# A change to a kernel

A Trainium2 kernel in raw Bass. Each change is traced through the code before it is run; then its result is given, and at the end why.

## The inputs

From the reference program:

~~~python
D_MODEL = 1024
BATCH = 1
SEQ = 1024
DEPTH = 1
N_MEM = 256
HEAD_DIM = 64
BLOCK = 128
WINDOW = 128
WIN_HEADS = 4
WIN_KV_HEADS = 2
DIFF_HEADS = 4
DIFF_QK_DIM = 64
DIFF_V_DIM = 2 * DIFF_QK_DIM
RWKV_HEADS = 4
RWKV_HEAD = 64
W_LORA = 64
A_LORA = 64
G_LORA = 128
X_HEADS = 4
X_HEAD_DIM = 128
D_FF = -(-8 * D_MODEL // (3 * 256)) * 256
RMS_EPS = 1e-6
GN_EPS = 64e-5
WIN_WIDTH = WIN_HEADS * HEAD_DIM
DIFF_WIDTH = DIFF_HEADS * DIFF_V_DIM
RWKV_WIDTH = RWKV_HEADS * RWKV_HEAD
MIX_WIDTH = WIN_WIDTH + DIFF_WIDTH + RWKV_WIDTH
RWKV_IN = 3 * RWKV_WIDTH + W_LORA + A_LORA + G_LORA
IN_SIZES = (WIN_WIDTH, WIN_KV_HEADS * HEAD_DIM, WIN_KV_HEADS * HEAD_DIM,
            2 * DIFF_HEADS * DIFF_QK_DIM, 2 * DIFF_HEADS * DIFF_QK_DIM, DIFF_WIDTH, RWKV_IN)
IN_WIDTH = sum(IN_SIZES)
RWKV_SIZES = (RWKV_WIDTH, RWKV_WIDTH, RWKV_WIDTH, W_LORA, A_LORA, G_LORA)
kernel_name = 'hybrid_parallel_heads_bidir_encoder'
f32 = jnp.float32
~~~

The reference program's inputs, by name, type and shape:

~~~text
x: float32 [1, 1024, 1024]
mem: float32 [1, 256, 1024]
norm_mix: float32 [1, 1024]
w_in: float32 [1, 1024, 3072]
win_sink: float32 [1, 4]
diff_lq1: float32 [1, 64]
diff_lk1: float32 [1, 64]
diff_lq2: float32 [1, 64]
diff_lk2: float32 [1, 64]
diff_subln: float32 [1, 128]
rwkv_conv: float32 [1, 3, 1024]
rwkv_w0: float32 [1, 2, 256]
rwkv_w_up: float32 [1, 2, 64, 256]
rwkv_a0: float32 [1, 2, 256]
rwkv_a_up: float32 [1, 2, 64, 256]
rwkv_g_up: float32 [1, 128, 256]
rwkv_k_k: float32 [1, 256]
rwkv_k_a: float32 [1, 256]
rwkv_r_k: float32 [1, 4, 64]
rwkv_ln_g: float32 [1, 256]
rwkv_ln_b: float32 [1, 256]
w_out: float32 [1, 1024, 1024]
norm_cross: float32 [1, 1024]
norm_mem: float32 [1024]
x_wq: float32 [1, 1024, 512]
x_wkv: float32 [1, 1024, 1024]
x_wo: float32 [1, 512, 1024]
norm_ffn: float32 [1, 1024]
ffn_w_gu: float32 [1, 1024, 5632]
ffn_w_down: float32 [1, 2816, 1024]
norm_final: float32 [1024]
~~~

## The kernel

This version passes the check below. Parts that the changes do not touch are left out, as marked.

~~~python
import math
from contextlib import ExitStack
import concourse.bass as bass
from concourse import mybir
F32 = mybir.dt.float32
F32R = mybir.dt.float32r
ALU = mybir.AluOpType
ACT = mybir.ActivationFunctionType
AX_X = mybir.AxisListType.X
P = 128
D = 1024
T = 1024
NT = T // P
KD = D // P
MEM = 256
# ... lines 16 to 18 left out
PK = 2
# ... lines 20 to 23 left out
C = 64
# ... lines 25 to 29 left out
C_ID = 0
# ... lines 31 to 37 left out
def build(nc, io):
    out = io["out"]
    ctx = ExitStack()
    with ctx:
        base = 16512
        def at(name, kib, shape, dt=F32):
            return nc.alloc_sbuf_tensor_at(name, [P] + list(shape), dt, offset=base + int(kib * 1024))
# ... lines 45 to 49 left out
        CN = at("CN", 30, [C_LEN])
        WA = at("WA", 35.25, [2, 256])
        GU = at("GU", 37.25, [256])
        BC = at("BC", 38.25, [1024])
        SM = at("SM", 42.25, [432])
        HH = at("HH", 44, [KD, T], F32R)
        HL = at("HL", 76, [KD, T], F32R)
        MIX = at("MIX", 108, [8, T])
        BQ = at("BQ", 140, [4, T])
        BK = at("BK", 156, [4, T])
# ... lines 60 to 62 left out
        XN = at("XN", 196, [2, D])
        E_ = at("E_", 124, [4, T])
        TAB = at("TAB", 188, [1920])
        AT_ = at("AT_", 195.5, [T])
        OB = at("OB", 199.5, [2, NT, 128])
# ... lines 68 to 80 stand in the diff
        VT = at("VT", 92, [NT, 2, 2, 64])
        KS = at("KS", 100, [2, T])
        KR = at("KR", 140, [2, 2, NCH, C])
        BKt = at("BKt", 156, [2, 2, NCH, C])
        S1_ = at("S1_", 172, [2, T])
        S2_ = at("S2_", 180, [2, T])
        S3_ = at("S3_", 188, [2, T])
        YF = at("YF", 172, [NT, 2, 2, 64])
        G1 = at("G1", 172, [4, 2, 2, 2, C])
        LT = at("LT", 180, [8, C])
        QQ = at("QQ", 182, [2, 8, C])
# ... lines 92 to 98 left out
        DD = at("DD", 202.25, [32])
        HT = at("HT", 202.5, [32])
        SCM = at("SCM", 196, [T])
        FO = at("FO", 180, [2, D])
        X = at("X", 140, [NT, D])
        AH = at("AH", 108, [4, T], F32R)
        AL = at("AL", 124, [4, T], F32R)
        XN2 = at("XN2", 172, [2, D])
        QC = at("QC", 180, [4, T])
        KM = at("KM", 196, [4, MEM])
        VM = at("VM", 200, [2, 512])
        GBM = at("GBM", 116, [D])
        GBC = at("GBC", 120, [D])
# ... lines 112 to 119 stand in the diff
        def sem(name):
            return ctx.enter_context(nc.semaphore(name))
        ID = CN[:, C_ID:C_ID + 128]
        ONES = CN[:, C_ONES:C_ONES + 128]
        I64 = CN[:, C_I64:C_I64 + 64]
        LNG, LNB, SUB, SINK = BC[:, 0:256], BC[:, 256:512], BC[:, 512:640], BC[:, 640:644]
        LQ = [BC[:, 648 + 64 * i:712 + 64 * i] for i in range(4)]
        VR = BC[0:38, 904:1024]
        SS, RS = SM[:, 0:8], SM[:, 8:16]
        LAM = SM[:, 16:20]
        MM, NM, LL = SM[:, 20:24], SM[:, 24:28], SM[:, 28:32]
        PT = SM[:, 32:70]
        RB = SM[:, 72:80]
        CO = SM[:, 80:96]
        HS, HR = SM[:, 96:104], SM[:, 104:112]
# ... lines 135 to 142 stand in the diff
        BS, BR = SM[:, 304:312], SM[:, 312:320]
        NMD, MD, LD = SM[:, 320:324], SM[:, 324:328], SM[:, 328:332]
        VROWS = XN[0:38, 0, 0:128]
        PTC_CONV, PTC_W0, PTC_A0, PTC_KK, PTC_KA, PTC_RK = 0, 24, 28, 32, 34, 36
        def col(i):
            return PT[:, i:i + 1]
        raw_full = [sem(f"raw_full{i}") for i in range(NRAW)]
        w_hi, w_lo, w_used = sem("w_hi"), sem("w_lo"), sem("w_used")
        consts_in, vecs_in, tab_in = sem("consts_in"), sem("vecs_in"), sem("tab_in")
        vec_t, vec_c = sem("vec_t"), sem("vec_c")
        dve_chain, act_chain, pool_chain = sem("dve_chain"), sem("act_chain"), sem("pool_chain")
# ... lines 154 to 156 left out
        def slab(w, c0, rows=D):
            return [(w, r, c0) for r in range(0, rows, PK * P)]
# ... lines 159 to 176 left out
        class Norm:
            def __init__(self, name, n):
                self.n = n
                self.full = [sem(f"{name}_full0"), sem(f"{name}_full1")]
                self.std, self.xn, self.tr, self.hi, self.lo = (sem(f"{name}_{k}") for k in ("std", "xn", "tr", "hi", "lo"))
        n1, nm, n2, n3 = Norm("n1", NT), Norm("nm", 2), Norm("n2", NT), Norm("n3", NT)
        gain_in = {k: sem(f"gain_{k}") for k in ("mix", "mem", "cross", "ffn", "final")}
        job_evac = sem("job_evac")
        NJ = len(proj_cols)
        jobs2 = ([("wout", i) for i in range(4)] + [("wkv", i) for i in range(4)] + [("wq", i) for i in range(2)]
                 + [("wo", i) for i in range(4)])
        job2_act, job2_dve = sem("job2_act"), sem("job2_dve")
        end2, e = [], 4 * NJ
        for kind, _ in jobs2:
# ... lines 191 to 195 left out
        for kind, _ in jobs2:
# ... lines 197 to 200 left out
                n_dve += 1
                evac_of.append((job2_dve, n_dve))
        qk_done, s_read, nm_done, exp_done = sem("qk_done"), sem("s_read"), sem("nm_done"), sem("exp_done")
        comb_done, tr_done, at_evac, pv_done, o_evac = (sem(k) for k in ("comb_done", "tr_done", "at_evac", "pv_done", "o_evac"))
# ... lines 205 to 212 stand in the diff
        g_pe, g_act, g_dve, g_pool = sem("g_pe"), sem("g_act"), sem("g_dve"), sem("g_pool")
        c_mm, c_z, y_mm, y_add = sem("c_mm"), sem("c_z"), sem("y_mm"), sem("y_add")
        p_s, p_mm, p_std, p_bon, p_g, p_y, p_tr, p_mix = (sem(k) for k in ("p_s", "p_mm", "p_std", "p_bon", "p_g", "p_y", "p_tr", "p_mix"))
        mix_hi, mix_lo, x_in = sem("mix_hi"), sem("mix_lo"), sem("x_in")
        c_qk, c_max, c_exp, c_p, c_tr, c_pt, c_pv, c_hi, c_lo = (
            sem(k) for k in ("c_qk", "c_max", "c_exp", "c_p", "c_tr", "c_pt", "c_pv", "c_hi", "c_lo"))
        f_silu, f_mul, f_hi, f_lo, f_add = (sem(k) for k in ("f_silu", "f_mul", "f_hi", "f_lo", "f_add"))
        l_std, l_o, out_done = sem("l_std"), sem("l_o"), [sem("out_done0"), sem("out_done1")]
# ... lines 221 to 224 left out
        def _(sp):
# ... lines 226 to 233 left out
            sp.dma_start(GB[:, :], io["norm_mix"][0:1, :].broadcast_to([P, D])).then_inc(gain_in["mix"], 16)
# ... lines 235 to 267 left out
        def _(pool):
            chain = [0]
            def link(ins):
                chain[0] += 1
                ins.then_inc(pool_chain, 1)
                pool.wait_ge(pool_chain, chain[0])
# ... lines 274 to 291 left out
            def lo(p):
                pool.wait_ge(w_hi, p + 1)
                pool.tensor_tensor(WL[:, p % NW], RAW[:, p % NRAW], WH[:, p % NW].bitcast(F32), ALU.subtract).then_inc(w_lo, 1)
# ... lines 295 to 299 left out
            pool.wait_ge(job_evac, 24)
# ... lines 301 to 303 left out
            for h in range(4):
                if h >= 2:
                    pool.wait_ge(qk_done, 16 * (h - 1))
                for c in range(2):
                    same, other = slice(64 * c, 64 * c + 64), slice(64 - 64 * c, 128 - 64 * c)
                    ins = stage(KST[same, h % 2, c, :], KST[other, h % 2, c, :], BK[same, h, :])
                ins.then_inc(k_staged, 1)
                for g in range(4):
# ... lines 312 to 314 left out
                    for c in range(2):
                        same, other = slice(64 * c, 64 * c + 64), slice(64 - 64 * c, 128 - 64 * c)
                        src = BQ[same, h, 2 * P * g:2 * P * (g + 1)]
                        link(stage(QST[same, n % 2, 0, c, :], QST[same, n % 2, 1, c, :], src))
                        for part in range(2):
                            ins = pool.tensor_copy(QST[other, n % 2, part, c, :], QST[same, n % 2, part, c, :].bitcast(F32))
                    ins.then_inc(q_staged, 1)
            for p in range(24, 4 * NJ):
                lo(p)
            pool.wait_ge(w_used, 4 * NJ)
            pool.dma_start(WB_[:, :, :], io["win_bias"].rearrange("p (h k) -> p h k", h=4)).then_inc(wb_in, 16)
            pool.memset(CIN[:, :, 0:1], 0.0)
            pool.memset(CIN[:, :, T + 1:T + 2], 0.0).then_inc(pads, 1)
            for p in range(4 * NJ, 4 * NJ + NRAW):
# ... lines 329 to 335 stand in the diff
                    pool.wait_ge(g_dve, G_DVE * NB)
                link(pool.memset(SCM[:, :], 1.0))
                pool.memset(SCM[:, 0:T:C], 0.0).then_inc(r_scm, 1)
                for b in range(NB):
# ... lines 340 to 344 left out
                    link(pool.tensor_tensor(QT0[:, :].rearrange("p (a b) k -> p a b k", b=2), abt,
                                            CN[:, C_LT[d]:C_LT[d] + 64].unsqueeze(1).unsqueeze(1).broadcast_to([P, 4, 2, 64]), ALU.mult))
                    pool.tensor_tensor(QQ[:, 1], QT0[:, :], I64.unsqueeze(1).broadcast_to([P, 8, 64]), ALU.subtract).then_inc(g_pool, 1)
                    for l, s in enumerate(LEVELS):
# ... lines 349 to 351 left out
                        pool.tensor_tensor(LT[:, :].rearrange("p (a b) k -> p a b k", b=2), abt,
                                           CN[:, m0:m0 + 64].unsqueeze(1).unsqueeze(1).broadcast_to([P, 4, 2, 64]), ALU.mult).then_inc(g_pool, 1)
# ... lines 354 to 356 left out
        def _(act):
            chain = [0]
            done_hi = [0]
            def link(ins):
                chain[0] += 1
                ins.then_inc(act_chain, 1)
                act.wait_ge(act_chain, chain[0])
            def hi(upto):
                while done_hi[0] < min(upto, len(pieces)):
# ... lines 366 to 370 left out
                    act.activation(WH[:, p % NW], RAW[:, p % NRAW], ACT.Copy).then_inc(w_hi, 1)
                    done_hi[0] += 1
            def norm(nn, src, junk, S, hdst, wait_src, width=P, dim=D):
                def stat(tt):
# ... lines 375 to 378 left out
                    act.activation(S[:, tt:tt + 1], S[:, tt:tt + 1], ACT.Sqrt, bias=RMS_EPS, scale=1.0 / dim).then_inc(nn.std, 1)
                stat(0)
                for tt in range(nn.n):
                    if tt + 1 < nn.n:
                        stat(tt + 1)
                    for b in range(2):
                        act.wait_ge(nn.tr, 2 * tt + b + 1)
                        act.activation(hdst(tt, b), PS[:, 2 * (tt % 4) + b, :].rearrange("p (k t) -> p k t", k=4), ACT.Copy).then_inc(nn.hi, 1)
# ... lines 387 to 390 left out
            def evac_proj(j):
                c0 = proj_cols[j]
                act.wait_ge(w_used, 4 * (j + 1))
                bank = [PS[:, 4 * (j % 2) + i, :] for i in range(4)]
                for i in range(4):
                    ct, half = i // 2, i % 2
                    t0 = half * 512
                    if BQ0 <= c0 < BK0:
                        k = (c0 - BQ0) // P + ct
                        act.activation(BQ[:, k, t0:t0 + 512], bank[i], ACT.Copy, scale=0.125).then_inc(job_evac, 1)
                    elif BK0 <= c0 < BV0:
                        k = (c0 - BK0) // P + ct
                        act.activation(BK[:, k, t0:t0 + 512], bank[i], ACT.Copy).then_inc(job_evac, 1)
                    elif BV0 <= c0 < CI0:
                        act.activation(BV[:, 2 * i:2 * i + 2, c0 - BV0:c0 - BV0 + PW], bank[i].rearrange("p (t c) -> p t c", t=2),
                                       ACT.Copy).then_inc(job_evac, 1)
                    elif c0 >= CI0:
# ... lines 408 to 420 stand in the diff
            for j in range(6):
                hi(min(4 * j + 10, 24))
                evac_proj(j)
            act.wait_ge(lam_s, 1)
            act.activation(LAM[:, 0:2], LAM[:, 0:2], ACT.Exp).then_inc(lam_e, 1)
            def d_exp(u):
                for i, c in enumerate((1, 0)):
# ... lines 428 to 432 left out
                    act.activation(e, e, ACT.Exp, bias=NMD[:, n % 4:n % 4 + 1], accum_out=LD[:, n % 4:n % 4 + 1]).then_inc(exp_done, 1)
# ... lines 434 to 437 left out
            def d_std(h):
                act.wait_ge(hs_done, h + 1)
                act.activation(HS, HS, ACT.Sqrt, bias=RMS_EPS, scale=1.0 / 128).then_inc(hstd, 1)
            def d_evac(h):
                for b in range(2):
                    act.wait_ge(ht_done, 2 * h + b + 1)
                    act.activation(MIX[:, h, b * 512:b * 512 + 512], PS[:, 7, :], ACT.Copy).then_inc(hm_evac, 1)
            d_exp(0)
            d_exp(1)
            for u in range(32):
                h, qb = u // 8, u % 8
                for b in range(2):
# ... lines 450 to 452 left out
                    act.activation(AT_[:, b * 512:b * 512 + 512], PS[:, 4 + b, :], ACT.Copy).then_inc(at_evac, 1)
# ... lines 454 to 458 left out
                act.activation(OB[:, h % 2, qb, :], PS[:, 6, 0:128], ACT.Copy, scale=CO[:, 4 * (u % 2):4 * (u % 2) + 1]).then_inc(o_evac, 1)
# ... lines 460 to 466 left out
            d_std(3)
            d_evac(3)
            act.wait_ge(qk_done, 64)
            for j in range(6, NJ):
# ... lines 471 to 491 stand in the diff
                act.activation(VT[:, tt].rearrange("p b a k -> p a b k"),
                               PS[:, tt // 2, 256 * (tt % 2):256 * (tt % 2) + 256].rearrange("p (a b k) -> p a b k", a=2, b=2),
                               ACT.Copy).then_inc(r_vte, 1)
            act.wait_ge(r_sq, 1)
# ... lines 496 to 500 left out
            for d in range(2):
# ... lines 502 to 504 left out
                for ct in range(2):
                    act.activation(S1_[:, ct, :].rearrange("p (b c) -> p b c", c=512), PS[:, 2 * ct:2 * ct + 2, :], ACT.Sigmoid, bias=col(PTC_W0 + 2 * d + ct))
                for ct in range(2):
                    a = act.activation(S3_[:, ct, :].rearrange("p (b c) -> p b c", c=512), PS[:, 4 + 2 * ct:6 + 2 * ct, :], ACT.Sigmoid, bias=col(PTC_A0 + 2 * d + ct))
# ... lines 509 to 516 left out
                act.activation(EH[:, :], HT[:, :], ACT.Exp).then_inc(r_exp, 1)
                for b in range(NB):
# ... lines 519 to 521 left out
                    act.activation(RH[:, :, 0, :], PS[:, 6, :].rearrange("p (u k) -> p u k", k=C), ACT.Copy).then_inc(g_act, 1)
                    act.activation(BT[:, :, :], PS[:, 7, :].rearrange("p (u k) -> p u k", k=C), ACT.Copy).then_inc(g_act, 1)
                    act.wait_ge(g_pe, pe0 + 4)
                    act.activation(KT[:, :, :], PS[:, 0, :].rearrange("p (u k) -> p u k", k=C), ACT.Copy).then_inc(g_act, 1)
                    act.wait_ge(g_pe, pe0 + 5)
                    act.activation(RH[:, :, 1, :], PS[:, 1, :].rearrange("p (u k) -> p u k", k=C), ACT.Copy).then_inc(g_act, 1)
# ... lines 528 to 542 left out
            act.activation(BON, PS[:, 2, 0:32], ACT.Copy).then_inc(p_bon, 1)
            for ct in range(2):
                for half in range(2):
                    act.wait_ge(p_tr, 2 * ct + half + 1)
                    act.activation(MIX[:, 6 + ct, half * 512:half * 512 + 512], PS[:, 2 * ct + half, :], ACT.Copy).then_inc(p_mix, 1)
            for k in range(8):
# ... lines 549 to 553 left out
                act.activation(HH[:, k, :], MIX[:, src, :], ACT.Copy).then_inc(mix_hi, 1)
# ... lines 555 to 560 left out
            def evac2(j):
                kind, i = jobs2[j]
                bank = 4 * (j % 2)
                act.wait_ge(w_used, end2[j])
                if kind == "wkv" and i < 2:
                    act.activation(KM[:, 2 * i:2 * i + 2, :], PS[:, bank, :].rearrange("p (c t) -> p c t", c=2), ACT.Copy).then_inc(job2_act, 1)
                elif kind == "wkv":
                    act.activation(VM[:, :, (i - 2) * PW:(i - 1) * PW], PS[:, bank, :].rearrange("p (t c) -> p t c", t=2), ACT.Copy).then_inc(job2_act, 1)
                elif kind == "wq":
                    act.activation(QC[:, 2 * i:2 * i + 2, :].rearrange("p k (b c) -> p (k b) c", c=512), PS[:, bank:bank + 4, :], ACT.Copy).then_inc(job2_act, 1)
            p0 = 4 * NJ
# ... lines 572 to 575 left out
            norm(n2, lambda tt: X[:, tt], lambda tt: XN2[:, tt % 2], AS,
                 lambda tt, b: HH[:, 4 * b:4 * b + 4, tt * P:(tt + 1) * P],
                 lambda tt: act.wait_ge(job2_dve, 4))
            for j in (8, 9):
# ... lines 580 to 597 stand in the diff
            norm(n3, lambda tt: X[:, tt], lambda tt: XN2[:, tt % 2], BS,
                 lambda tt, b: HH[:, 4 * b:4 * b + 4, tt * P:(tt + 1) * P],
                 lambda tt: act.wait_ge(job2_dve, 8))
            for i in range(FF_ITERS + 1):
                q0 = ff0(i)
                if i < FF_ITERS:
# ... lines 604 to 612 left out
                    for k in range(4):
                        act.wait_ge(f_mul, 4 * i + k + 1)
                        act.activation(AH[:, 2 * (i % 2) + k // 2, 512 * (k % 2):512 * (k % 2) + 512],
                                       FU[:, k // 2, 512 * (k % 2):512 * (k % 2) + 512], ACT.Copy).then_inc(f_hi, 1)
                hi(q0 + 16)
            for tt in range(NT):
# ... lines 619 to 624 left out
                act.activation(FS[:, tt:tt + 1], FS[:, tt:tt + 1], ACT.Sqrt, bias=RMS_EPS, scale=1.0 / D).then_inc(l_std, 1)
        @block.vector
        def _(dve):
            chain = [0]
            def link(ins):
                chain[0] += 1
                ins.then_inc(dve_chain, 1)
                dve.wait_ge(dve_chain, chain[0])
            TT, TS, STT = dve.tensor_tensor, dve.tensor_scalar, dve.scalar_tensor_tensor
            def norm(nn, src, dst, S, R, gb, gain, hdst, ldst):
                def scale(tt):
# ... lines 636 to 666 left out
            def d_max(u):
# ... lines 668 to 670 left out
                for i, c in enumerate((1, 0)):
# ... lines 672 to 677 left out
                    t0 = 896 - P * qb
                    ins = dve.tensor_tensor_reduce(E_[:, n % 4, :].rearrange("p (b c) -> p b c", c=512), PS[:, 2 * c:2 * c + 2, :],
                                                   TAB[:, t0:t0 + T].rearrange("p (b c) -> p b c", c=512), 1.0, -3.0e38, ALU.add, ALU.max,
                                                   MD[:, n % 4:n % 4 + 1])
                    ins.then_inc(s_read, 1)
                    dve.wait_ge(s_read, 2 * u + i + 1)
                    TS(NMD[:, n % 4:n % 4 + 1], MD[:, n % 4:n % 4 + 1], -1.0, None, ALU.mult).then_inc(nm_done, 1)
            def d_sums(h):
                dve.wait_ge(sq_done, h + 1)
                dve.tensor_reduce(HS, BQ[:, h, :].rearrange("p (t c) -> p t c", t=NT), AX_X, ALU.add).then_inc(hs_done, 1)
            def d_scale(h):
# ... lines 689 to 692 left out
                link(TS(o, o, 1.0 - LAM_INIT, None, ALU.mult))
                TT(BQ[:, h, :].rearrange("p (t c) -> p t c", t=NT), o, SUB.unsqueeze(1).broadcast_to([P, NT, 128]), ALU.mult).then_inc(hn_done, 1)
            d_max(0)
            d_max(1)
            for u in range(32):
# ... lines 698 to 702 left out
                link(dve.reciprocal(CO[:, k:k + 2], LD[:, e0:e0 + 2]))
                link(TS(CO[:, k + 2:k + 3], LD[:, e0:e0 + 1], CO[:, k + 1:k + 2], LAM[:, 2:3], ALU.mult, ALU.mult))
                STT(E_[:, e0, :], E_[:, e1, :], CO[:, k + 2:k + 3], E_[:, e0, :], ALU.mult, ALU.add).then_inc(comb_done, 1)
                if u + 2 < 32:
                    d_max(u + 2)
                if u % 8 == 1 and u > 8:
                    d_sums(u // 8 - 1)
                if u % 8 == 3 and u > 8:
# ... lines 711 to 738 stand in the diff
                link(TS(CV[:, c, :], CIN[:, c, 0:T], col(PTC_CONV + c), None, ALU.mult))
                link(STT(CV[:, c, :], CIN[:, c, 1:T + 1], col(PTC_CONV + 8 + c), CV[:, c, :], ALU.mult, ALU.add))
                ins = STT(CV[:, c, :], CIN[:, c, 2:T + 2], col(PTC_CONV + 16 + c), CV[:, c, :], ALU.mult, ALU.add)
            ins.then_inc(r_conv, 1)
            dve.wait_ge(r_conv, 1)
            for ct in range(2):
                ins = TS(KK[:, ct, :], CV[:, 2 + ct, :], col(PTC_KK + ct), None, ALU.mult)
            ins.then_inc(r_sq, 1)
            dve.wait_ge(r_std, 1)
            link(TS(S2_[:, :, :], S2_[:, :, :], 1e-12, None, ALU.max))
            link(dve.reciprocal(S2_[:, :, :], S2_[:, :, :]))
# ... lines 750 to 754 left out
            for d in range(2):
# ... lines 756 to 758 left out
                for ct in range(2):
                    ins = dve.tensor_tensor_scan(S2_[:, ct, :], SCM[:, :], S1_[:, ct, :], 0.0, ALU.mult, ALU.add)
# ... lines 761 to 763 left out
                TT(S1_[:, :, :], S2_[:, :, :], S1_[:, :, :], ALU.subtract).then_inc(r_c, 1)
                dve.wait_ge(r_exp, d + 1)
                for ct in range(2):
                    ins = TS(S2_[:, ct, :], S3_[:, ct, :], -1.0, col(PTC_KA + ct), ALU.add, ALU.mult)
# ... lines 768 to 782 left out
                for b in range(NB):
# ... lines 784 to 786 left out
                    for k in range(4):
                        ins = TT(G1[:, k].rearrange("p a b c k -> p (a b) (c k)"), PS[:, k, :].rearrange("p (a c) -> p a c", c=128),
# ... lines 789 to 792 left out
                    for hp in range(2):
                        for t in range(2):
                            ins = TT(QQ[:, 0, 4 * t + 2 * hp:4 * t + 2 * hp + 2, :], PS[:, 4 + hp, 128 * t:128 * t + 128].rearrange("p (a k) -> p a k", k=C),
# ... lines 796 to 828 left out
                for i in range(1, NCH - 1):
                    dve.wait_ge(c_mm, 14 * d + i)
                    for ct in range(2):
                        ins = STT(KR[:, 0, ct, order[i + 1], :], PS[:, 0, 64 * ct:64 * ct + 64], DD[:, 16 * ct + order[i]:16 * ct + order[i] + 1],
# ... lines 833 to 846 left out
            TT(y32, y32, GM.unsqueeze(2).broadcast_to([P, 32, C]), ALU.subtract).then_inc(p_s, 1)
            dve.wait_ge(p_std, 1)
            dve.tensor_reduce(GV, S2_[:, :, :].rearrange("p a (c k) -> p (a c) k", k=C), AX_X, ALU.add).then_inc(p_s, 1)
# ... lines 850 to 859 left out
            for hp in range(2):
                ins = TT(YF[:, :, :, hp, :], gate[:, :, hp], YY[:, :, hp], ALU.mult)
            ins.then_inc(p_y, 1)
            dve.wait_ge(p_tr, 4)
            for k in range(8):
                src = (4, 5, 0, 1, 2, 3, 6, 7)[k]
                dve.wait_ge(mix_hi, k + 1)
                TT(HL[:, k, :], MIX[:, src, :], HH[:, k, :].bitcast(F32), ALU.subtract).then_inc(mix_lo, 1)
            mt = "p a (k t) -> p (a k) t"
            norm(nm, lambda tt: MX[:, tt], lambda tt: XN2[:, tt], MS, MR, GBM[:, :], "mem",
                 lambda tt, b: AH[:, :, :].rearrange(mt, k=4)[:, 4 * b:4 * b + 4, tt * P:(tt + 1) * P],
                 lambda tt, b: AL[:, :, :].rearrange(mt, k=4)[:, 4 * b:4 * b + 4, tt * P:(tt + 1) * P])
            def add_x(j, i):
                dve.wait_ge(w_used, end2[j])
                for k in range(4):
                    xs = X[:, 2 * k:2 * k + 2, i * PW:(i + 1) * PW]
                    ins = TT(xs, PS[:, 4 * (j % 2) + k, :].rearrange("p (t c) -> p t c", t=2), xs, ALU.add)
                ins.then_inc(job2_dve, 1)
            dve.wait_ge(x_in, 16 * NT)
            for i in range(4):
                add_x(i, i)
# ... lines 881 to 896 stand in the diff
            dve.wait_ge(job2_dve, 8)
            norm(n3, lambda tt: X[:, tt], lambda tt: XN2[:, tt % 2], BS, BR, GBF[:, :], "ffn",
                 lambda tt, b: HH[:, 4 * b:4 * b + 4, tt * P:(tt + 1) * P], lambda tt, b: HL[:, 4 * b:4 * b + 4, tt * P:(tt + 1) * P])
            for i in range(FF_ITERS + 1):
                if i < FF_ITERS:
# ... lines 902 to 908 left out
                    for k in range(4):
                        c0, a = 512 * (k % 2), 2 * (i % 2) + k // 2
                        dve.wait_ge(f_hi, 4 * i + k + 1)
                        TT(AL[:, a, c0:c0 + 512], FU[:, k // 2, c0:c0 + 512], AH[:, a, c0:c0 + 512].bitcast(F32), ALU.subtract).then_inc(f_lo, 1)
                if i:
                    for s in range(4):
# ... lines 915 to 917 left out
                        for k in range(4):
                            xs = X[:, 2 * k:2 * k + 2, s * PW:(s + 1) * PW]
                            TT(xs, PS[:, 4 * (s % 2) + k, :].rearrange("p (t c) -> p t c", t=2), xs, ALU.add).then_inc(f_add, 1)
            dve.wait_ge(gain_in["final"], 16)
            for tt in range(NT):
                dve.wait_ge(l_std, tt + 1)
                link(dve.reciprocal(FR[:, tt:tt + 1], FS[:, tt:tt + 1]))
                STT(FO[:, tt % 2], X[:, tt], FR[:, tt:tt + 1], GBL[:, :], ALU.mult, ALU.mult).then_inc(l_o, 1)
        @block.tensor
        def _(pe):
# ... lines 928 to 934 left out
            def feature_job(npieces, ah, al, where, starts=lambda ct, i: True, cts=(0, 1), cols=((0, 512), (512, 512)), extra=None):
                for q in range(npieces):
                    wh, wl = take()
                    for k in range(PK):
                        kt = q * PK + k
                        first, last = kt == 0, kt == npieces * PK - 1
# ... lines 941 to 981 left out
            def proj(j):
                if j >= 2:
                    pe.wait_ge(job_evac, 4 * (j - 1))
                c0, bank = proj_cols[j], 4 * (j % 2)
                if BV0 <= c0 < CI0:
                    token_job(4, hh, hl, bank)
                elif c0 == AK0:
                    def values(wh, wl, k, kt, first, last):
                        for tt in range(NT):
                            mm = token_mm(PS[:, bank + 2 + tt // 4, P * (tt % 4):P * (tt % 4) + P], wh[:, k, P:2 * P], wl[:, k, P:2 * P], hh, hl, kt, tt,
                                          first and tt % 4 == 0, last)
                        return mm
# ... lines 994 to 1023 left out
            for u in range(32):
# ... lines 1025 to 1028 left out
                for b in range(2):
                    if u:
                        pe.wait_ge(at_evac, 2 * (u - 1) + b + 1)
                    for k in range(4):
                        kt = 4 * b + k
                        mm = pe.transpose(PS[:, 4 + b, k * P:(k + 1) * P], E_[:, (2 * u) % 4, kt * P:(kt + 1) * P], ID)
# ... lines 1035 to 1040 left out
                mm.then_inc(pv_done, 1)
                if qb == 4 and h:
                    d_head(h - 1)
            d_head(3)
            pe.wait_ge(hm_evac, 8)
# ... lines 1046 to 1085 stand in the diff
                    mm = pe.transpose(PS[:, tt // 2, 256 * (tt % 2) + P * ct:256 * (tt % 2) + P * ct + P], CV[:, 4 + ct, tt * P:(tt + 1) * P], ID)
                if tt % 2:
                    mm.then_inc(r_vt, 1)
            pe.wait_ge(r_act, 1)
            for ct in range(2):
                for half in range(2):
                    mm = pe.matmul(PS[:, 4 + 2 * ct + half, :], ONES, S1_[:, ct, 512 * half:512 * half + 512], start=True, stop=True)
# ... lines 1093 to 1098 left out
            for d in range(2):
                for ct in range(2):
                    for half in range(2):
                        t0 = 512 * half
# ... lines 1103 to 1229 left out
            for j, (kind, i) in enumerate(jobs2):
                if j >= 2:
                    pe.wait_ge(*evac_of[j - 2])
                bank = 4 * (j % 2)
                if kind == "wout":
                    token_job(4, hh, hl, bank)
                elif kind == "wkv" and i < 2:
                    feature_job(4, mh, ml, lambda ct, _: PS[:, bank, 256 * ct:256 * ct + 256], starts=lambda ct, _: ct == 0, cols=((0, 256),))
                elif kind == "wkv":
                    token_job(4, mh, ml, bank, nt=2)
                elif kind == "wq":
# ... lines 1241 to 1244 left out
                    feature_job(4, hh, hl, lambda ct, k: PS[:, bank + 2 * ct + k, :])
                else:
                    if i == 0:
                        pe.wait_ge(*evac_of[9])
                        cross()
# ... lines 1250 to 1275 stand in the diff
            norm(n3, lambda tt: XN2[:, tt % 2])
            for i in range(FF_ITERS + 1):
                if i < FF_ITERS:
                    if i == 1:
                        pe.wait_ge(f_silu, 4)
                    elif i:
# ... lines 1282 to 1285 left out
                    elif i:
# ... lines 1287 to 1335 left out
~~~

## The check

Each version is built for the chip and then run in the instruction-level simulator with its race detector on. The run must end, and the outputs must be finite and agree with the reference within bounds. A version can fail by a data race, a semaphore race, a deadlock, NaN or inf, wrong values, a read of memory that it has not written, or a refusal by the build. The simulator fills memory that was never written with NaN and refuses most reads of bytes that still belong to an earlier tile.

## Change 1, to the kernel above

~~~diff
--- before.py
+++ after.py
@@ -68,13 +68,12 @@
         KST = at("KST", 0, [2, 2, T], F32R)
         QST = at("QST", 16, [2, 2, 2, 2 * P], F32R)
         CIN = at("CIN", 140, [8, T + 2])
-        AQ = at("AQ", 173, [2, T])
-        AK = at("AK", 181, [2, T])
-        AV = at("AV", 189, [NT, 128])
-        WP_ = at("WP_", 44, [4, 384])
-        WT_ = at("WT_", 50, [12, 128])
-        WO_ = at("WO_", 56, [256])
-        WB_ = at("WB_", 58, [4, 384])
+        QW = at("QW", 173, [4, T], F32R)
+        KW = at("KW", 189, [2, 2, T], F32R)
+        AV = at("AV", 132, [NT, 128])
+        WP_ = at("WP_", 44, [3, 2, 384])
+        WT_ = at("WT_", 53, [2, 6, 128])
+        WB_ = at("WB_", 59, [4, 384])
         CV = at("CV", 44, [8, T])
         KK = at("KK", 76, [2, T])
         YY = at("YY", 84, [NT, 2, 2, 64])
@@ -112,8 +111,8 @@
         GBF = at("GBF", 196, [D])
         GBL = at("GBL", 200, [D])
         MX = at("MX", 180, [2, D])
-        CP = at("CP", 172, [1024])
-        CPT = at("CPT", 176, [1024])
+        CP = at("CP", 44, [2, 1024])
+        CPT = at("CPT", 52, [2, 1024])
         ACTB = at("ACTB", 172, [2, T])
         FU = at("FU", 180, [2, T])
         PS = ctx.enter_context(nc.psum_tensor("PS", [P, 8, 512], F32))
@@ -135,8 +134,8 @@
         GS, GM = SM[:, 112:144], SM[:, 144:176]
         GV = SM[:, 176:208]
         BON = SM[:, 208:240]
-        WM, WL4, WD4, WR = SM[:, 240:244], SM[:, 244:248], SM[:, 248:252], SM[:, 252:256]
-        CM, CL, CR = SM[:, 256:260], SM[:, 260:264], SM[:, 264:268]
+        WM, WSUM, WSNK, WR = (SM[:, c:c + 6] for c in (332, 338, 344, 350))
+        CM, CL, CR = (SM[:, c:c + 8] for c in (356, 364, 372))
         MS, MR = SM[:, 268:270], SM[:, 270:272]
         FS, FR = SM[:, 272:280], SM[:, 280:288]
         AS, AR = SM[:, 288:296], SM[:, 296:304]
@@ -205,8 +204,13 @@
         sq_done, hs_done, hstd, hn_done, ht_done, hm_evac = (sem(k) for k in ("sq_done", "hs_done", "hstd", "hn_done", "ht_done", "hm_evac"))
         lam_s, lam_e = sem("lam_s"), sem("lam_e")
         k_staged, q_staged = sem("k_staged"), sem("q_staged")
-        wb_in, w_qk, w_nm, w_exp, w_r, w_tr, w_pt, w_pv, w_on, w_ot, w_mix = (
-            sem(k) for k in ("wb_in", "w_qk", "w_nm", "w_exp", "w_r", "w_tr", "w_pt", "w_pv", "w_on", "w_ot", "w_mix"))
+        wb_in, qw_lo, w_qk, w_nm, w_exp, w_p, w_tr, w_pt, w_pv, w_mix = (
+            sem(k) for k in ("wb_in", "qw_lo", "w_qk", "w_nm", "w_exp", "w_p", "w_tr", "w_pt", "w_pv", "w_mix"))
+        NWU = 2 * NT
+        def window(u):
+            qb, kv = u // 2, u % 2
+            first, last = max(0, qb - 1), min(NT - 1, qb + 1)
+            return qb, kv, first, last - first + 1
         pads, r_conv, r_vt, r_vte, r_sq, r_kn, r_std, r_act, r_kk = (
             sem(k) for k in ("pads", "r_conv", "r_vt", "r_vte", "r_sq", "r_kn", "r_std", "r_act", "r_kk"))
         r_z, r_sig, r_c, r_exp, r_pre, r_scm, r_eh = (sem(k) for k in ("r_z", "r_sig", "r_c", "r_exp", "r_pre", "r_scm", "r_eh"))
@@ -329,7 +333,7 @@
                 lo(p)
             for d in range(2):
                 if d == 0:
-                    pool.wait_ge(w_mix, NT)
+                    pool.wait_ge(w_mix, NWU)
                 else:
                     pool.wait_ge(g_act, G_ACT * NB)
                     pool.wait_ge(g_pe, G_PE * NB)
@@ -408,13 +412,16 @@
                         k = (c0 - CI0) // P + ct
                         act.activation(CIN[:, k, 1 + t0:1 + t0 + 512], bank[i], ACT.Copy).then_inc(job_evac, 1)
                     elif c0 == AQ0:
-                        act.activation(AQ[:, ct, t0:t0 + 512], bank[i], ACT.Copy, scale=0.125).then_inc(job_evac, 1)
+                        for hp in range(2):
+                            rows = slice(64 * hp, 64 * hp + 64)
+                            a = act.activation(QW[rows, 2 * ct + hp, t0:t0 + 512], bank[i][rows], ACT.Copy, scale=0.125)
+                        a.then_inc(job_evac, 1)
                     elif i < 2:
                         t0 = i * 512
-                        act.activation(AK[0:64, 0, t0:t0 + 512], bank[i][0:64], ACT.Copy)
-                        act.activation(AK[64:128, 0, t0:t0 + 512], bank[i][0:64], ACT.Copy)
-                        act.activation(AK[0:64, 1, t0:t0 + 512], bank[i][64:128], ACT.Copy)
-                        act.activation(AK[64:128, 1, t0:t0 + 512], bank[i][64:128], ACT.Copy).then_inc(job_evac, 1)
+                        for kv in range(2):
+                            for hp in range(2):
+                                a = act.activation(KW[64 * hp:64 * hp + 64, kv, 0, t0:t0 + 512], bank[i][64 * kv:64 * kv + 64], ACT.Copy)
+                        a.then_inc(job_evac, 1)
                     else:
                         act.activation(AV[:, 4 * (i - 2):4 * (i - 2) + 4, :], bank[i].rearrange("p (t c) -> p t c", t=4),
                                        ACT.Copy).then_inc(job_evac, 1)
@@ -471,21 +478,34 @@
                 hi(min(4 * j + 10, 4 * NJ + NRAW))
                 evac_proj(j)
             hi(4 * NJ + NRAW)
-            for qb in range(NT):
-                lo_, hi_ = max(0, qb - 1), min(NT - 1, qb + 1)
-                n = (hi_ - lo_ + 1) * P
-                act.wait_ge(w_nm, qb + 1)
-                for h in range(4):
-                    act.activation(WP_[:, h, 0:n], WP_[:, h, 0:n], ACT.Exp, bias=WM[:, h:h + 1], accum_out=WL4[:, h:h + 1])
-                act.activation(WD4, WD4, ACT.Exp).then_inc(w_exp, 1)
-                act.wait_ge(w_tr, qb + 1)
-                if qb:
-                    act.wait_ge(w_pv, qb)
-                for b in range(3):
-                    a = act.activation(WT_[:, 4 * b:4 * b + 4, :], PS[:, 4 + b, :].rearrange("p (k q) -> p k q", k=4), ACT.Copy)
+            def w_exps(u):
+                _, _, _, nk = window(u)
+                act.wait_ge(w_nm, u + 1)
+                for g in range(2):
+                    c = 2 * (u % 3) + g
+                    act.activation(WP_[:, u % 3, g, 0:nk * P], WP_[:, u % 3, g, 0:nk * P], ACT.Exp, bias=WM[:, c:c + 1], accum_out=WSUM[:, c:c + 1])
+                snk = WSNK[:, 2 * (u % 3):2 * (u % 3) + 2]
+                act.activation(snk, snk, ACT.Exp).then_inc(w_exp, 1)
+            def w_out_evac(u):
+                qb, kv, _, _ = window(u)
+                act.wait_ge(w_pv, u + 1)
+                act.activation(MIX[:, 4 + kv, qb * P:(qb + 1) * P], PS[:, 6 + u % 2, 0:P], ACT.Copy).then_inc(w_mix, 1)
+            w_exps(0)
+            w_exps(1)
+            for u in range(NWU):
+                _, _, _, nk = window(u)
+                if u + 2 < NWU:
+                    w_exps(u + 2)
+                act.wait_ge(w_tr, u + 1)
+                if u >= 2:
+                    act.wait_ge(w_pv, u - 1)
+                a = act.activation(WT_[:, u % 2, 0:4, :], PS[:, 4, :].rearrange("p (k q) -> p k q", k=4), ACT.Copy)
+                if nk == 3:
+                    a = act.activation(WT_[:, u % 2, 4:6, :], PS[:, 5, 0:256].rearrange("p (k q) -> p k q", k=2), ACT.Copy)
                 a.then_inc(w_pt, 1)
-                act.wait_ge(w_ot, qb + 1)
-                act.activation(MIX[:, 4:6, qb * P:(qb + 1) * P], PS[:, 7, 256:512].rearrange("p (k q) -> p k q", k=2), ACT.Copy).then_inc(w_mix, 1)
+                if u:
+                    w_out_evac(u - 1)
+            w_out_evac(NWU - 1)
             act.wait_ge(r_conv, 1)
             for tt in range(NT):
                 act.wait_ge(r_vt, tt // 2 + 1)
@@ -580,18 +600,29 @@
                 hi(p0 + 4 * j + 10)
                 evac2(j)
             sc = 128 ** -0.5
+            def c_exps(qb):
+                act.wait_ge(c_max, qb + 1)
+                if qb >= 2:
+                    act.wait_ge(c_tr, qb - 1)
+                for h in range(4):
+                    c = 4 * (qb % 2) + h
+                    a = act.activation(CP[:, qb % 2, h * 256:h * 256 + 256], PS[:, 6 * (qb % 2) + h // 2, 256 * (h % 2):256 * (h % 2) + 256], ACT.Exp,
+                                       bias=CM[:, c:c + 1], scale=sc, accum_out=CL[:, c:c + 1])
+                a.then_inc(c_exp, 1)
+            def c_first(qb):
+                act.wait_ge(c_pv, qb + 1)
+                act.activation(AH[:, :, qb * P:(qb + 1) * P], PS[:, 4 + qb % 2, :].rearrange("p (k t) -> p k t", k=4), ACT.Copy).then_inc(c_hi, 1)
+            c_exps(0)
             for qb in range(NT):
-                act.wait_ge(c_max, qb + 1)
-                for h in range(4):
-                    a = act.activation(CP[:, h * 256:h * 256 + 256], PS[:, h // 2, 256 * (h % 2):256 * (h % 2) + 256], ACT.Exp,
-                                       bias=CM[:, h:h + 1], scale=sc, accum_out=CL[:, h:h + 1])
-                a.then_inc(c_exp, 1)
+                if qb + 1 < NT:
+                    c_exps(qb + 1)
                 act.wait_ge(c_tr, qb + 1)
+                if qb >= 2:
+                    act.wait_ge(c_pv, qb - 1)
+                act.activation(CPT[:, qb % 2, :].rearrange("p (b c) -> p b c", c=512), PS[:, 2:4, :], ACT.Copy).then_inc(c_pt, 1)
                 if qb:
-                    act.wait_ge(c_pv, qb)
-                act.activation(CPT[:, :].rearrange("p (b c) -> p b c", c=512), PS[:, 2:4, :], ACT.Copy).then_inc(c_pt, 1)
-                act.wait_ge(c_pv, qb + 1)
-                act.activation(AH[:, :, qb * P:(qb + 1) * P], PS[:, 4, :].rearrange("p (k t) -> p k t", k=4), ACT.Copy).then_inc(c_hi, 1)
+                    c_first(qb - 1)
+            c_first(NT - 1)
             hi(p0 + 40 + 6)
             for j in range(10, 14):
                 hi(p0 + 40 + 2 * (j - 9) + 5)
@@ -711,28 +742,52 @@
                     d_scale(u // 8 - 1)
             d_sums(3)
             d_scale(3)
+            dve.wait_ge(job_evac, 4 * (NJ - 1))
+            for ct in range(2):
+                for half in range(2):
+                    for hp in range(2):
+                        rows, other, t = slice(64 * hp, 64 * hp + 64), slice(64 - 64 * hp, 128 - 64 * hp), slice(512 * half, 512 * half + 512)
+                        STT(QW[other, 2 * ct + hp, t], PS[rows, 4 * ((NJ - 2) % 2) + 2 * ct + half, :], 0.125, QW[rows, 2 * ct + hp, t].bitcast(F32),
+                            ALU.mult, ALU.subtract)
+            dve.wait_ge(job_evac, 4 * (NJ - 1) + 2)
+            for half in range(2):
+                for kv in range(2):
+                    for hp in range(2):
+                        rows, t = slice(64 * kv, 64 * kv + 64), slice(512 * half, 512 * half + 512)
+                        ins = TT(KW[64 * hp:64 * hp + 64, kv, 1, t], PS[rows, 4 * ((NJ - 1) % 2) + half, :], KW[rows, kv, 0, t].bitcast(F32), ALU.subtract)
+            ins.then_inc(qw_lo, 1)
             dve.wait_ge(wb_in, 16)
-            for qb in range(NT):
-                lo_, hi_ = max(0, qb - 1), min(NT - 1, qb + 1)
-                n = (hi_ - lo_ + 1) * P
-                off = (lo_ - (qb - 1)) * P
-                dve.wait_ge(w_qk, qb + 1)
-                if qb:
-                    dve.wait_ge(w_tr, qb)
-                for h in range(4):
-                    ins = dve.tensor_tensor_reduce(WP_[:, h, 0:n], PS[:, h, 0:n], WB_[:, h, off:off + n], 1.0, -3.0e38, ALU.add, ALU.max,
-                                                   WM[:, h:h + 1])
+            def w_max(u):
+                _, kv, first, nk = window(u)
+                off, n, m = (first - (u // 2 - 1)) * P, nk * P, WM[:, 2 * (u % 3):2 * (u % 3) + 2]
+                dve.wait_ge(w_qk, u + 1)
+                if u >= 3:
+                    dve.wait_ge(w_tr, u - 2)
+                for g in range(2):
+                    ins = dve.tensor_tensor_reduce(WP_[:, u % 3, g, 0:n], PS[:, 2 * (u % 2) + g, 0:n], WB_[:, 2 * kv + g, off:off + n], 1.0, -3.0e38,
+                                                   ALU.add, ALU.max, m[:, g:g + 1])
                 link(ins)
-                link(TT(WM, WM, SINK, ALU.max))
-                link(TT(WD4, SINK, WM, ALU.subtract))
-                TS(WM, WM, -1.0, None, ALU.mult).then_inc(w_nm, 1)
-                dve.wait_ge(w_exp, qb + 1)
-                link(TT(WL4, WL4, WD4, ALU.add))
-                link(dve.reciprocal(WR, WL4))
-                dve.wait_ge(w_pv, qb + 1)
-                TT(WO_[:, :].rearrange("p (h c) -> p h c", h=4), PS[:, 7, 0:256].rearrange("p (h c) -> p h c", h=4),
-                   WR.unsqueeze(2).broadcast_to([P, 4, 64]), ALU.mult).then_inc(w_on, 1)
-            dve.wait_ge(w_mix, NT)
+                sink = SINK[:, 2 * kv:2 * kv + 2]
+                link(TT(m, m, sink, ALU.max))
+                link(TT(WSNK[:, 2 * (u % 3):2 * (u % 3) + 2], sink, m, ALU.subtract))
+                TS(m, m, -1.0, None, ALU.mult).then_inc(w_nm, 1)
+            def w_norm(u):
+                _, _, _, nk = window(u)
+                c = slice(2 * (u % 3), 2 * (u % 3) + 2)
+                dve.wait_ge(w_exp, u + 1)
+                link(TT(WR[:, c], WSUM[:, c], WSNK[:, c], ALU.add))
+                link(dve.reciprocal(WR[:, c], WR[:, c]))
+                pr = WP_[:, u % 3, :, 0:nk * P]
+                TT(pr, pr, WR[:, c].unsqueeze(2).broadcast_to([P, 2, nk * P]), ALU.mult).then_inc(w_p, 1)
+            w_max(0)
+            w_max(1)
+            w_norm(0)
+            for u in range(NWU):
+                if u + 2 < NWU:
+                    w_max(u + 2)
+                if u + 1 < NWU:
+                    w_norm(u + 1)
+            dve.wait_ge(w_mix, NWU)
             dve.wait_ge(pads, 1)
             dve.wait_ge(job_evac, 4 * NJ)
             for c in (4, 5, 2, 3, 6, 7, 0, 1):
@@ -881,16 +936,21 @@
             dve.wait_ge(job2_dve, 4)
             norm(n2, lambda tt: X[:, tt], lambda tt: XN2[:, tt % 2], AS, AR, GBC[:, :], "cross",
                  lambda tt, b: HH[:, 4 * b:4 * b + 4, tt * P:(tt + 1) * P], lambda tt, b: HL[:, 4 * b:4 * b + 4, tt * P:(tt + 1) * P])
+            def c_prob(qb):
+                c = slice(4 * (qb % 2), 4 * (qb % 2) + 4)
+                dve.wait_ge(c_qk, qb + 1)
+                link(dve.tensor_reduce(CM[:, c], PS[:, 6 * (qb % 2):6 * (qb % 2) + 2, :].rearrange("p b (h c) -> p (b h) c", h=2), AX_X, ALU.max))
+                TS(CM[:, c], CM[:, c], -(128 ** -0.5), None, ALU.mult).then_inc(c_max, 1)
+                dve.wait_ge(c_exp, qb + 1)
+                link(dve.reciprocal(CR[:, c], CL[:, c]))
+                p4 = CP[:, qb % 2, :].rearrange("p (h c) -> p h c", h=4)
+                TT(p4, p4, CR[:, c].unsqueeze(2).broadcast_to([P, 4, 256]), ALU.mult).then_inc(c_p, 1)
+            c_prob(0)
             for qb in range(NT):
-                dve.wait_ge(c_qk, qb + 1)
-                link(dve.tensor_reduce(CM, PS[:, 0:2, :].rearrange("p b (h c) -> p (b h) c", h=2), AX_X, ALU.max))
-                TS(CM, CM, -(128 ** -0.5), None, ALU.mult).then_inc(c_max, 1)
-                dve.wait_ge(c_exp, qb + 1)
-                link(dve.reciprocal(CR, CL))
-                p4 = CP[:, :].rearrange("p (h c) -> p h c", h=4)
-                TT(p4, p4, CR.unsqueeze(2).broadcast_to([P, 4, 256]), ALU.mult).then_inc(c_p, 1)
+                if qb + 1 < NT:
+                    c_prob(qb + 1)
                 dve.wait_ge(c_hi, qb + 1)
-                TT(AL[:, :, qb * P:(qb + 1) * P], PS[:, 4, :].rearrange("p (k t) -> p k t", k=4),
+                TT(AL[:, :, qb * P:(qb + 1) * P], PS[:, 4 + qb % 2, :].rearrange("p (k t) -> p k t", k=4),
                    AH[:, :, qb * P:(qb + 1) * P].bitcast(F32), ALU.subtract).then_inc(c_lo, 1)
             for i in range(4):
                 add_x(10 + i, i)
@@ -1046,40 +1106,44 @@
             for j in range(6, NJ):
                 proj(j)
             pe.wait_ge(job_evac, 4 * NJ)
-            for qb in range(NT):
-                lo_, hi_ = max(0, qb - 1), min(NT - 1, qb + 1)
-                nk = hi_ - lo_ + 1
-                if qb:
-                    pe.wait_ge(w_nm, qb)
-                for h in range(4):
-                    kv, r = h // 2, slice(64 * (h % 2), 64 * (h % 2) + 64)
-                    mm = pe.matmul(PS[:, h, 0:nk * P], AQ[r, kv, qb * P:(qb + 1) * P], AK[r, kv, lo_ * P:(hi_ + 1) * P], start=True, stop=True)
+            pe.wait_ge(qw_lo, 1)
+            def w_scores(u):
+                qb, kv, first, nk = window(u)
+                if u >= 2:
+                    pe.wait_ge(w_nm, u - 1)
+                for g in range(2):
+                    for part in range(2):
+                        mm = pe.matmul(PS[:, 2 * (u % 2) + g, 0:nk * P], QW[:, 2 * kv + g, qb * P:(qb + 1) * P], KW[:, kv, part, first * P:(first + nk) * P],
+                                       start=part == 0, stop=part == 1, skip_group_check=True)
                 mm.then_inc(w_qk, 1)
-                pe.wait_ge(w_exp, qb + 1)
-                if qb:
-                    pe.wait_ge(w_pt, qb)
-                for h in range(4):
-                    for k in range(3):
-                        if k < nk:
-                            i = 3 * h + k
-                            mm = pe.transpose(PS[:, 4 + i // 4, P * (i % 4):P * (i % 4) + P], WP_[:, h, k * P:(k + 1) * P], ID)
-                        elif qb == 0:
-                            i = 3 * h + k
-                            mm = pe.transpose(PS[:, 4 + i // 4, P * (i % 4):P * (i % 4) + P], ID, ID)
+            def w_values(u):
+                qb, kv, first, nk = window(u)
+                pe.wait_ge(w_pt, u + 1)
+                if u >= 2:
+                    pe.wait_ge(w_mix, u - 1)
+                for k in range(nk):
+                    for g in range(2):
+                        mm = pe.matmul(PS[64 * g:64 * g + 64, 6 + u % 2, 0:P], AV[:, first + k, 64 * kv:64 * kv + 64], WT_[:, u % 2, nk * g + k, :],
+                                       start=k == 0, stop=k == nk - 1, skip_group_check=True)
+                mm.then_inc(w_pv, 1)
+            w_scores(0)
+            w_scores(1)
+            for u in range(NWU):
+                _, _, _, nk = window(u)
+                if u + 2 < NWU:
+                    w_scores(u + 2)
+                pe.wait_ge(w_p, u + 1)
+                if u:
+                    pe.wait_ge(w_pt, u)
+                for g in range(2):
+                    for k in range(nk):
+                        i = nk * g + k
+                        mm = pe.transpose(PS[:, 4 + i // 4, P * (i % 4):P * (i % 4) + P], WP_[:, u % 3, g, k * P:(k + 1) * P], ID)
                 mm.then_inc(w_tr, 1)
-                pe.wait_ge(w_pt, qb + 1)
-                if qb:
-                    pe.wait_ge(w_mix, qb)
-                for h in range(4):
-                    kv = h // 2
-                    for k in range(nk):
-                        mm = pe.matmul(PS[:, 7, 64 * h:64 * h + 64], WT_[:, 3 * h + k, :], AV[:, lo_ + k, 64 * kv:64 * kv + 64], start=(k == 0), stop=(k == nk - 1))
-                mm.then_inc(w_pv, 1)
-                pe.wait_ge(w_on, qb + 1)
-                for k in range(2):
-                    mm = pe.transpose(PS[:, 7, 256 + P * k:256 + P * k + P], WO_[:, P * k:P * k + P], ID)
-                mm.then_inc(w_ot, 1)
-            pe.wait_ge(w_mix, NT)
+                if u:
+                    w_values(u - 1)
+            w_values(NWU - 1)
+            pe.wait_ge(w_mix, NWU)
             pe.wait_ge(r_conv, 1)
             for tt in range(NT):
                 for ct in range(2):
@@ -1250,26 +1314,35 @@
                     token_job(2, oh, ol, bank)
                 if kind == "wq" and i == 1:
                     def cross():
+                        def scores(qb):
+                            if qb >= 2:
+                                pe.wait_ge(c_exp, qb - 1)
+                            for h in range(4):
+                                mm = pe.matmul(PS[:, 6 * (qb % 2) + h // 2, 256 * (h % 2):256 * (h % 2) + 256], QC[:, h, qb * P:(qb + 1) * P], KM[:, h, :],
+                                               start=True, stop=True, skip_group_check=True)
+                            mm.then_inc(c_qk, 1)
+                        def values(qb):
+                            pe.wait_ge(c_pt, qb + 1)
+                            if qb >= 2:
+                                pe.wait_ge(c_lo, qb - 1)
+                            for h in range(4):
+                                for m in range(2):
+                                    mm = pe.matmul(PS[:, 4 + qb % 2, P * h:P * h + P], VM[:, m, P * h:P * h + P], CPT[:, qb % 2, P * (2 * h + m):P * (2 * h + m) + P],
+                                                   start=(m == 0), stop=(m == 1), skip_group_check=True)
+                            mm.then_inc(c_pv, 1)
+                        scores(0)
                         for qb in range(NT):
+                            if qb + 1 < NT:
+                                scores(qb + 1)
                             if qb:
-                                pe.wait_ge(c_exp, qb)
-                            for h in range(4):
-                                mm = pe.matmul(PS[:, h // 2, 256 * (h % 2):256 * (h % 2) + 256], QC[:, h, qb * P:(qb + 1) * P], KM[:, h, :], start=True, stop=True, skip_group_check=True)
-                            mm.then_inc(c_qk, 1)
+                                values(qb - 1)
                             pe.wait_ge(c_p, qb + 1)
                             if qb:
                                 pe.wait_ge(c_pt, qb)
                             for k in range(8):
-                                mm = pe.transpose(PS[:, 2 + k // 4, P * (k % 4):P * (k % 4) + P], CP[:, P * k:P * k + P], ID)
+                                mm = pe.transpose(PS[:, 2 + k // 4, P * (k % 4):P * (k % 4) + P], CP[:, qb % 2, P * k:P * k + P], ID)
                             mm.then_inc(c_tr, 1)
-                            pe.wait_ge(c_pt, qb + 1)
-                            if qb:
-                                pe.wait_ge(c_lo, qb)
-                            for h in range(4):
-                                for m in range(2):
-                                    mm = pe.matmul(PS[:, 4, P * h:P * h + P], VM[:, m, P * h:P * h + P], CPT[:, P * (2 * h + m):P * (2 * h + m) + P],
-                                                   start=(m == 0), stop=(m == 1), skip_group_check=True)
-                            mm.then_inc(c_pv, 1)
+                        values(NT - 1)
                         pe.wait_ge(c_lo, NT)
             for e in evac_of[12:]:
                 pe.wait_ge(*e)
~~~

### Trace

1. Diff, in order.
 - Memory map: QW at 173 (16 KiB), KW at 189 (16 KiB), AV to 132, WP_ 44 (three slots), WT_ 53 (two slots), WB_ 59. CP moves to 44 and CPT to 52, two slots each.
 - SM columns: WM, WSUM, WSNK, WR at 332–355; CM, CL, CR at 356–379.
 - Semaphores: qw_lo and w_p added; w_r, w_on, w_ot gone. `window(u)` gives 16 units.
 - Pool: waits `w_mix` for NWU instead of NT.
 - ACT: evacuation into QW/KW, window loop over u, cross loop with `c_exps` and `c_first`.
 - DVE: low parts of QW/KW, `w_max`/`w_norm`, `c_prob`.
 - PE: `w_scores`/`w_values`, then `scores`/`values` in cross.

2. Memory map: does a new buffer cover live bytes? QW spans 173–189 and KW 189–205; CIN ends at 140 + 32.0625 = 172.0625. KW covers TAB, AT_ and part of OB. ACT writes QW and KW after `d_evac(3)`, which waits `ht_done` for all four heads, and after `qk_done` 64. By then the differential heads have finished with TAB and AT_; OB's last readers sit in partly hidden lines, but they feed the head transposes that `ht_done` counts. AV at 132–136 lies on E_ slot 2, whose last transpose precedes the same point, and on MIX[6], written much later by `p_mix`. WP_, WT_, WB_ fill 44–65 inside HH. The pool waits `w_used` for `4 * NJ` before the WB_ DMA, so the projection reads of HH are over. CV at 44 starts after `dve.wait_ge(w_mix, NWU)`. Closed.

3. SM columns: 332–379 lie inside 432, above LD's end at 332. A hidden user of those columns cannot be excluded, but none is printed.

4. Low parts: the DVE waits `job_evac, 4 * (NJ - 1)` and reads the banks of job NJ-2, then waits two more and reads the first two banks of job NJ-1. With 256-wide jobs NJ is 12, so banks 0–3 and then 4, 5. ACT is then only in banks 6, 7. That the AQ and AK jobs stand last rests on hidden `proj_cols`. PE waits `job_evac, 4 * NJ` and `qw_lo, 1` before writing banks 0–3. Each DVE instruction has one PSUM and one SBUF input. Values: rows of the head hold the high part, the other 64 rows the low part; KW part 0 holds K high on both halves and part 1 K low. The two accumulated matmuls sum all four products. Closed.

5. Window banks: `w_scores(u)` writes banks `2 * (u % 2) + g` after `w_nm, u - 1`, so unit u-2 has been read. Transposes use banks 4 and 5 after `w_pt, u`; with nk = 2, indices 0–3 fill bank 4; with nk = 3, indices 4, 5 fill 256 columns of bank 5, as ACT copies. `w_values(u)` uses bank `6 + u % 2` after `w_mix, u - 1`. Its two groups interleave in one bank, but at partitions 0–63 and 64–127. The Trainium skill's PSUM page states that the first matmul of a group clears bits only over the bank and the quadrants it writes, so neither clears the other's sums.

6. Window slots: `w_max(3)` reuses slot 0 after `w_tr, 1`, when unit 0 has been transposed. WT_[u % 2] is rewritten after `w_pv, u - 1`.

7. Window progress: DVE runs max 0, max 1, norm 0, then (max 2, norm 1), (max 3, norm 2). ACT runs exps 0, 1, then 2, `w_tr` 1, copy; then 3, `w_tr` 2, copy, evacuate 0. Norm 1 needs `w_exp` 2, already given. Max 3 needs `w_tr` 1, which needs `w_p` 1 from norm 0. A middle trip, u = 7: max 9 needs `w_tr` 7, which needs norm 6, issued two trips before. `w_values(15)` needs `w_mix` 14, given in ACT's last trip by evacuating unit 13 in trip 14. The DVE never waits on an ACT output evacuation inside the loop. Closed.

8. Cross memory: CP and CPT at 44–60 lie on HH. PE waits `evac_of[9]` before `cross()`, so the wq reads of HH are complete, and ACT's writes follow its own `evac2(9)`. Banks: scores 0, 1 or 6, 7; transposes 2, 3; values 4 or 5. `scores(2)` waits `c_exp, 1`. No overlap.

9. Cross progress, three queues by hand.
 - PE: `scores(0)`, `scores(1)`, `c_p` 1, transposes, `c_tr` = 1; then `scores(2)` after `c_exp` 1, `c_qk` = 3; `values(0)` after `c_pt` 1, `c_pv` = 1.
 - DVE: `c_prob(0)` gives `c_max` = 1, waits `c_exp` 1, gives `c_p` = 1. Trip 0: `c_prob(1)` gives `c_max` = 2, waits `c_exp` 2, gives `c_p` = 2; next is `dve.wait_ge(c_hi, qb + 1)`, that is `c_hi` ≥ 1.
 - ACT: `c_exps(0)`. Trip 0: `c_exps(1)`, `c_exp` = 2, `c_tr` 1, CPT copy, `c_pt` = 1; `if qb:` is false, so no `c_first`. Trip 1: `c_exps(2)`, whose first line is `act.wait_ge(c_max, qb + 1)`, `c_max` ≥ 3.

10. Can anything release either wait? `c_max` reaches 3 only in `c_prob(2)`, which the DVE issues in trip 1, behind its wait for `c_hi` 1. `c_hi` reaches 1 only in `c_first(0)`, which ACT issues in trip 1, behind `c_exps(2)`. Each queue issues in order, so DVE stands at `c_hi` 1 while `c_max` is 2, and ACT stands at `c_max` 3 while `c_hi` is 0. PE completes `values(0)` and the transposes of block 1, then stops at `scores(3)`, which wants `c_exp` 2 (met), and at `values(1)`, which wants `c_pt` 2. It feeds neither side. The cycle does not depend on timing.

11. Forecast: the window rewrite and the new address overlays close on the printed waits. The cross loop holds a certain cycle between ACT and DVE over `c_max` and `c_hi` at the third block, met on every schedule. A hang is expected.

Verdict before the run: it deadlocks (chance of passing: 3 in 100).

### Result

The version deadlocked.

~~~text
DeadlockException: Deadlock detected!
simulate(): machine quiescent with 61 timeline(s) still parked — deadlock:
  core 0 I-1425: parked on SemWait { wait: SyncWait { sync_type: semaphore, id: 103, ant_name: Some("w_hi"), wait_mode: sem_ge_imm, wait_value: Some(95), wait_reg: None }, receive_overhead_ns: 35 }
  core 0 I-14577: parked on SemWait { wait: SyncWait { sync_type: semaphore, id: 219, ant_name: Some("c_pt"), wait_mode: sem_ge_imm, wait_value: Some(2), wait_reg: None }, receive_overhead_ns: 29 }
[cut]
~~~

## Trying a fix

Step 10 found it: `c_pt` 2 is PE at `values(1)`, behind ACT at `c_max` 3 and DVE at `c_hi` 1; `w_hi` 95 is likely Pool, starved by ACT. The report is cut. The DVE's low part must trail one block, like `c_first`.

~~~diff
--- before.py
+++ after.py
@@ -946,11 +946,15 @@
                 p4 = CP[:, qb % 2, :].rearrange("p (h c) -> p h c", h=4)
                 TT(p4, p4, CR[:, c].unsqueeze(2).broadcast_to([P, 4, 256]), ALU.mult).then_inc(c_p, 1)
+            def c_second(qb):
+                dve.wait_ge(c_hi, qb + 1)
+                TT(AL[:, :, qb * P:(qb + 1) * P], PS[:, 4 + qb % 2, :].rearrange("p (k t) -> p k t", k=4),
+                   AH[:, :, qb * P:(qb + 1) * P].bitcast(F32), ALU.subtract).then_inc(c_lo, 1)
             c_prob(0)
             for qb in range(NT):
                 if qb + 1 < NT:
                     c_prob(qb + 1)
-                dve.wait_ge(c_hi, qb + 1)
-                TT(AL[:, :, qb * P:(qb + 1) * P], PS[:, 4 + qb % 2, :].rearrange("p (k t) -> p k t", k=4),
-                   AH[:, :, qb * P:(qb + 1) * P].bitcast(F32), ALU.subtract).then_inc(c_lo, 1)
+                if qb:
+                    c_second(qb - 1)
+            c_second(NT - 1)
             for i in range(4):
                 add_x(10 + i, i)
~~~

`c_prob(2)` now precedes the first `c_hi` wait, so `c_max` reaches 3 and ACT goes on to `c_first(0)`. Later trips repeat this, and `c_lo` still totals NT. `values(qb)` needs `c_lo` `qb - 1`, given one DVE trip before PE's trip `qb`, so two value banks suffice. CR reuse is ordered through `c_tr` and `c_exp`. The remaining risk is a fault after the hang, or in left-out lines, such as an overlapping buffer; a pass is likely. Chance of passing: 84 in 100.

The patched version passed the check.

The run confirms that a low part trailing by one more block removes the cycle: the check passes, though the patched version was not run on a chip. The try's "must trail one block" is too strict: by the printed waits, ACT issuing `c_first(qb)` in trip `qb` would also break the cycle, since `c_hi` 1 would then come before ACT's wait for `c_max` 3; that was not run. PE issues `values(qb)` in its trip `qb + 1`, the last after the loop, and the DVE gives the `c_lo` count that it needs in trip `qb - 1`. The patch cures the fault and keeps every stage of the change; the low part of block `qb` is merely issued after `c_prob(qb + 2)`, where there is one, instead of directly after `c_prob(qb + 1)`. The owner of the `w_hi` wait remains a guess, marked as likely. The printed window loop shows no like place to mend.

## Why change 1 failed

An in-order queue stands at its wait, and everything behind it stands too; the Trainium skill states that ScalarE and VectorE queues are strict FIFO. Before the change ACT and DVE finished block `qb` in the same trip, so neither engine's wait stood ahead of work that the other needed for it. A chip would hang too; not run.

The trace in hindsight. Steps 9 and 10 decided it, by the right cause. Step 10 is false in "then stops at `scores(3)`": its wait, `c_exp` 2, is met, so PE issues it and stops only in `values(1)`. Step 7 is false in "given in ACT's last trip by evacuating unit 13 in trip 14": the last trip is u = 15, which evacuates unit 14; unit 13 is evacuated in trip 14, one earlier, and the step's conclusion stands. Step 2 is not exact in "KW covers TAB": TAB spans 188–195.5, so its first KiB lies under QW; QW is written after the same waits, so the conclusion stands. Step 2 (OB's readers), step 3 (other users of the columns) and step 4 (order of `proj_cols`) rested on left-out lines. The pass of the patched version settles those doubts for the simulator, since it keeps these lines.

To carry over. When a loop across engines is software-pipelined, check that no queue's wait stands ahead of work that another engine needs before it can release that wait, by running each in-order queue through the first blocks and the last with semaphore values. Delaying the consuming steps of two engines by the same number of trips is one way to get there, as here, and not a requirement.
